# Hybrid gated-delta and gated-linear attention block with gated feed-forward

A Trainium2 kernel in Tile, and a series of changes to it. Each change is traced through the code, then its result is given.

The kernel streams its weights in granules: `fetch` starts the DMA of a granule's `raw` tile on A, `split` cuts it on A and V into a high and a low float32r part, and PE multiplies both parts into PSUM banks. `run_granules` drives this in a Python loop that at iteration i fetches granule i+3, splits granule i+2 after the first unit (after the sixth while `hooks` remain), and runs granule i's units. Side work such as the two attention branches, the norms and the re-layout of activations lives in generators that `tick` and `need` advance between matmul units, paced by a modelled clock. The up and gate projections use a seven-product block scheme whose operands `t_n2` prepares in tiles handed out by `places`. Tile orders reads and writes and assigns pool slots, while the code order inside `tc.manual_schedule()` sets what each engine is given next.

## The inputs

The reference program's inputs, by name, type and shape:

~~~text
x: float32 [1, 512, 2048]
meta_tokens: float32 [16, 2048]
attn_norm_w: float32 [1, 2048]
w_in: float32 [1, 2048, 7200]
gdn_conv_w: float32 [1, 4, 3072]
gdn_a_log: float32 [1, 8]
gdn_dt_bias: float32 [1, 8]
gdn_norm_w: float32 [1, 128]
gla_gate_w2: float32 [1, 16, 512]
gla_gate_b: float32 [1, 512]
gla_norm_w: float32 [1, 256]
w_out: float32 [1, 2048, 2048]
ffn_norm_w: float32 [1, 2048]
w_gate: float32 [1, 2048, 5632]
w_up: float32 [1, 2048, 5632]
w_down: float32 [1, 5632, 2048]
final_norm_w: float32 [2048]
~~~

## The kernel

This version passes the check below. Parts that the changes do not touch are left out, as marked.

~~~python
import math
from contextlib import ExitStack
import concourse.bass as bass
import concourse.tile as tile
from concourse import mybir
from concourse.masks import make_identity
from concourse._compat import with_exitstack
F32 = mybir.dt.float32
F32R = mybir.dt.float32r
I32 = mybir.dt.int32
AF = mybir.ActivationFunctionType
ALU = mybir.AluOpType
AX = mybir.AxisListType.X
PSUM = bass.MemoryType.PSUM
DRAM = bass.MemoryType.DRAM
P = 128
D = 2048
KT = D // P
NM = 16
T = 512
NT = T // P
L = NM + T
HL = L // 2
DFF = 5632
EPS = 1e-6
GH, DK = 8, 128
LH = 4
O_Q, O_K, O_V, O_Z, O_A = 0, 1024, 2048, 3072, 4096
O_LQ, O_LK, O_LV, O_LR, O_LO = 4112, 4624, 5136, 6160, 7184
NCH = 5
AR = 21
TB = 11
RAW = 2
WB = 3
DMA_NS = (500, 3500)
SEM_NS = 200
WARM = 9
ORDER = "q0 k0 a0 v0 q1 k1 v1 q2 k2 v2 q3 k3 v3 Q0 V0 V1 Q1 V2 V3 z0 z1 z2 z3 R0 R1 R2 R3"
ZC = 1
EAGER = 1
LATE = 3
SPARE = 2
LIM = 6500
SP_CONV = 2
SP_GLA = 2
SQ = 1
SG = 1
INV = 2
PTB = 8
UB = 3
T4 = 2
N2S = 24
KBLK = (12, 12, 10, 6, 4)
CS = [NM] + [P] * 4
CO = [0] + [NM + P * i for i in range(4)]
class Clock:
    now = 0.0
    last = None
    dma = 0.0
    chain = 0.0
class Paced:
    def __init__(self, eng, clock, fixed, rate):
        self.eng, self.clock, self.fixed, self.rate = eng, clock, fixed, rate
        self.end = 0.0
    def __getattr__(self, name):
        f, ck = getattr(self.eng, name), self.clock
        def issue(*args, **kw):
            out = kw.get("out", args[0] if args else None)
            if name == "dma_start":
                ck.dma = max(ck.dma + DMA_NS[0], ck.chain + DMA_NS[1])
            elif self.rate is None:
                n = math.prod(out.shape[1:])
                cost = n / 2.4 * (1 if kw.get("rhs", out).dtype == F32R else 4) + 4
                ck.now += cost
                ck.chain = max(ck.chain, ck.now) + SEM_NS
# ... lines 76 to 87 left out
):
    nc = tc.nc
    clock = Clock()
    V, A, G, PE, SP = (Paced(*a) for a in (
# ... lines 92 to 94 left out
    LN_EXP = "natural_log_exp_and_others"
    def pool(stack, name, **kw):
        return stack.enter_context(tc.tile_pool(name=name, bufs=kw.pop("bufs", 1), **kw))
    const = pool(ctx, "const")
    wp = pool(ctx, "wp")
    psD = pool(ctx, "psD", bufs=4, space=PSUM)
    psM = pool(ctx, "psM", bufs=4, space=PSUM)
    dram = pool(ctx, "dram", bufs=2, space=DRAM)
    sMx, sAr, sNB, sNA = ExitStack(), ExitStack(), ExitStack(), ExitStack()
    mx = pool(sMx, "mx")
    ar = pool(sAr, "ar", bufs=AR)
    npB = pool(sNB, "npB")
    npA = pool(sNA, "npA", side="right")
    def pd(name):
        return psD.tile([P, 512], F32, name=name, tag="d")
    def pm(name):
        return psM.tile([P, 512], F32, name=name, tag="m")
    live, promised = [0], [0]
    def ta(name, w=L):
        live[0] += 1
        return ar.tile([P, 536], F32, name=name, tag="a")[:, 0:w]
    def tb(name, dt=F32):
        return mx.tile([P, 2, P], dt, name=name, tag="b", bufs=TB)
    def two(ap):
        return ap.rearrange("p (h c) -> p h c", h=2)
    def flat(ap):
        return ap.rearrange("p a b -> p (a b)")
    tasks = []
    def tick():
        for t in list(tasks):
            if max(V.end, A.end) > clock.now + LIM:
                break
            if t[1] <= clock.now:
                step(t)
        clock.chain = clock.now
    def step(t):
        clock.chain = clock.now
        clock.dma = 0.0
        t[1] = math.inf
        try:
            t[1] = (next(t[0]) or 0) + max(clock.chain, clock.dma)
        except StopIteration:
            tasks.remove(t)
    def spawn(gen):
        tasks.append([gen, 0])
    def drain():
        while tasks:
            clock.now += 500
            tick()
    def need(ok):
        stop = clock.now + 1e6
        while not ok():
            assert clock.now < stop
            clock.now += 200
            tick()
    hooks = []
    flags = set()
    def until(f):
        while f not in flags:
            yield
    def free(n):
        live[0] -= n
    def room(n, spare):
        while live[0] + n > AR - spare:
            yield
    def room_now(n):
        promised[0] -= n
        need(lambda: live[0] + n <= AR)
    held = {}
    def acquire(tag, n=1):
        while held.get(tag, 0) >= n:
            yield
        held[tag] = held.get(tag, 0) + 1
    def release(tag):
        held[tag] -= 1
    granules = []
    state = {"dma": 0, "split": 0}
    def grow(i):
        while len(granules) <= i and jobs:
            next_job()
    def fetch(i, eng=A):
        grow(i)
        while state["dma"] <= min(i, len(granules) - 1):
            g = granules[state["dma"]]
            g["raw"] = wp.tile([P, g["kk"], g["cols"]], F32, name="raw", tag="raw", bufs=RAW)
            for ap, c in g["loads"]:
                eng.dma_start(out=g["raw"][:, :, c:c + ap.shape[-1]], in_=ap)
            state["dma"] += 1
    def split(i):
        grow(i)
        while state["split"] <= min(i, len(granules) - 1):
            fetch(state["split"])
            g = granules[state["split"]]
            state["split"] += 1
            raw = g.pop("raw")
            if "split" in g:
                g["w"] = g["split"](raw)
                continue
            last_split()
            h = wp.tile([P, g["kk"], g["cols"]], F32R, name="wh", tag="wh", bufs=WB)
            l = wp.tile([P, g["kk"], g["cols"]], F32R, name="wl", tag="wl", bufs=WB)
            A.copy(out=h, in_=raw)
            V.tensor_tensor(out=l, in0=raw, in1=h.bitcast(F32), op=ALU.subtract)
            g["w"] = (h, l)
    def run_granules(a, b):
        for i in range(a, b):
            g = granules[i]
            split(i + WB - 2)
            fetch(i + WB + RAW - 2)
            for n, u in enumerate(g["units"]):
                u(*g["w"])
                clock.chain = clock.now
                if n == (5 if hooks else 0):
                    split(i + WB - 1)
                if hooks:
                    hooks.pop(0)()
                else:
                    tick()
            split(i + WB - 1)
            g.pop("w", None)
            if g["after"]:
                g["after"]()
    A.preload_act_table_set(LN_EXP)
    ident = const.tile([P, P], F32, name="ident")
    make_identity(nc, ident)
    onesR = const.tile([P, P], F32R, name="onesR")
    ones = onesR.bitcast(F32)
    one_c = const.tile([P, 1], F32, name="one_c")
    V.memset(one_c, 1.0)
    V.tensor_copy(out=onesR, in_=one_c.to_broadcast([P, P]))
    eps_c = const.tile([P, 1], F32, name="eps_c")
    V.memset(eps_c, EPS)
    eps_q = const.tile([P, 1], F32, name="eps_q")
    V.memset(eps_q, EPS * DK)
    colA = const.tile([P, P], F32, name="colA")
    colB = const.tile([P, 8], F32, name="colB")
    rowsA, rowsB = mx.tile([P, P], F32, name="rowsA"), tb("rowsB")
    rowsB = flat(rowsB)[:, 0:P]
    mt = [mx.tile([P, 4, 2, P], F32, name="nt", tag="nt", bufs=2).rearrange("p a b c -> p (a b c)") for _ in range(2)]
# ... lines 234 to 241 left out
    tri = mx.tile([P, P], F32, name="tri")
    suR = mx.tile([P, P], F32R, name="suR")
    su = suR.bitcast(F32)
    hi64 = mx.tile([P, 1], F32, name="hi64")
    rowm = mx.tile([P, NCH], F32, name="rowm")
    bd32 = mx.tile([P, P], F32, name="bd32")
    lm = {s: mx.tile([P, 64], F32, name=f"lm{s}") for s in (1, 2, 4, 8, 16, 32, 64)}
    alog_b = mx.tile([P, GH], F32, name="alog_b")
    dtb_b = mx.tile([P, GH], F32, name="dtb_b")
    z64 = mx.tile([P, 2, P], F32, name="z64")
    z128 = mx.tile([P, 2, P], F32, name="z128")
    idd = dram.tile([33, 32], F32, name="idd", tag="idd", bufs=1)
    ntms = [mx.tile([32, 2, 32], F32, name=f"ntm{i}") for i in range(2)]
    def t_consts():
        G.affine_select(out=tri, in_=ones, pattern=[[1, P]], compare_op=ALU.is_ge, fill=0.0, base=0,
                        channel_multiplier=-1)
        G.tensor_tensor(out=suR, in0=ones, in1=tri, op=ALU.subtract)
        V.memset(hi64, 0.0)
        V.memset(hi64[64:128], 1.0)
# ... lines 261 to 266 left out
        def blocks(dst, step, w):
            n, m = dst.shape[1:]
            G.affine_select(out=dst, in_=ones[:, 0:n * m].rearrange("p (n m) -> p n m", m=m),
                            pattern=[[-step, n], [0, m]], compare_op=ALU.is_ge, fill=0.0, base=0, channel_multiplier=1)
            G.affine_select(out=dst, in_=dst, pattern=[[step, n], [0, m]], compare_op=ALU.is_ge, fill=0.0,
                            base=w - 1, channel_multiplier=-1)
# ... lines 273 to 289 left out
        flags.add("consts")
    def rstd_of(dst, ssq, n):
        A.activation(out=dst, in_=ssq, func=AF.Ln, bias=eps_c[0:ssq.shape[0]], scale=1.0 / n)
        A.activation(out=dst, in_=dst, func=AF.Exp, scale=-0.5)
# ... lines 294 to 305 left out
    nA = [npA.tile([P, 8, L], F32R, name=f"nA{i}") for i in range(2)]
    nB = [npB.tile([P, 8, L], F32R, name=f"nB{i}") for i in range(2)]
    def nk(k):
        return [(nA if k < 8 else nB)[i][:, k % 8, :] for i in range(2)]
    R1 = const.tile([P, L], F32, name="R1")
    xv = x.rearrange("b (t p) d -> p (b t) d", p=P)
    ssq = const.tile([P, NT, 4], F32, name="ssq")
    ssm4 = const.tile([NM, 4], F32, name="ssm4")
    ssm = const.tile([NM, 1], F32, name="ssm")
    rs4 = const.tile([P, NT], F32, name="rs4")
    xq = [[ta(f"x{g}_{t}", 512) for t in range(NT)] for g in range(4)]
    def load_x(g):
        for t in range(NT):
            SP.dma_start(out=xq[g][t], in_=xv[:, t, 512 * g:512 * g + 512])
# ... lines 320 to 332 left out
    def n_tile(k):
        ps = pm("xT")
        for t in range(NT):
            PE.transpose(out=ps[:, P * t:P * t + P], in_=xq[k // 4][t][:, P * (k % 4):P * (k % 4) + P],
                         identity=ident)
        h, l = nk(k)
        A.activation(out=h[:, NM:L], in_=ps, func=AF.Copy, scale=aw[:, k:k + 1])
        V.scalar_tensor_tensor(out=l[:, NM:L], in0=ps, scalar=aw[:, k:k + 1], in1=h[:, NM:L].bitcast(F32),
                               op0=ALU.mult, op1=ALU.subtract)
        n_done[0] = k + 1
    def junk():
        return mx.tile([P, L], F32, name="sg1", tag="sg1", bufs=SG)[:, 0:512]
    def x_sq(g, t):
        A.activation(out=junk(), in_=xq[g][t], func=AF.Square, accum_out=ssq[:, t, g:g + 1])
    def m_sq(g):
        A.activation(out=junk()[0:NM], in_=mt[g // 2][0:NM, 512 * (g % 2):512 * (g % 2) + 512], func=AF.Square,
                     accum_out=ssm4[:, g:g + 1])
    def t_norm():
        V.tensor_reduce(out=rs4, in_=ssq, axis=AX, op=ALU.add)
        V.tensor_reduce(out=ssm, in_=ssm4, axis=AX, op=ALU.add)
        rstd_of(rs4, rs4, D)
        rstd_of(ssm, ssm, D)
        yield
        yield from row_bcast((R1[:, 0:NM], ssm, mx.tile([P, L], F32, name="dg", tag="sg1", bufs=SG)),
                             (R1[:, NM:L], rs4, mx.tile([P, L], F32, name="dg", tag="sq", bufs=SQ)))
        flags.add("R1")
    w_in_v = w_in[0].rearrange("(k p) c -> p k c", p=P)
    def job(loads, evac, full=True, cols=256, mw=P, kk=4, after=None, mid=None, begin=None, hv=None):
        nct = max(1, cols // P)
        hv = hv or ([(0, HL), (HL, L)] if full else [(NM, L)])
        bank = {}
        def unit(ct, k, i):
            def f(wh, wl):
                if k == 0:
                    if ct == 0 and begin:
                        begin()
                    bank[ct] = [pd("dn") for _ in hv]
                w_h, w_l = (w[:, i, mw * ct:mw * ct + mw] for w in (wh, wl))
                need(lambda: k < n_done[0])
                n_h, n_l = nk(k)
                for lhs, mov, pi in ((w_h, n_h, 0), (w_h, n_l, 1), (w_l, n_h, 2)):
                    for hi, (a, b) in enumerate(hv):
                        mm(out=bank[ct][hi][0:mw, 0:b - a], lhsT=lhs, rhs=mov[:, a:b],
                           start=(k == 0 and pi == 0), stop=(k == KT - 1 and pi == 2))
                if k == KT - 1:
                    need(lambda: "R1" in flags)
                    for hi, (a, b) in enumerate(hv):
                        evac(ct, bank[ct][hi][0:mw, 0:b - a], a, b)
            return f
# ... lines 382 to 386 left out
    def r1_evac(dst):
        def ev(ct, ps, a, b):
            V.tensor_tensor(out=dst[ct][:, a:b], in0=ps, in1=R1[0:ps.shape[0], a:b], op=ALU.mult)
        return ev
    tokc = mx.tile([P, NCH, 32], F32, name="tokc")
    gT = mx.tile([P, NCH, GH], F32, name="gT")
    gTH = mx.tile([P, NCH, GH], F32R, name="gTH")
    gTL = mx.tile([P, NCH, GH], F32R, name="gTL")
    bT = mx.tile([P, NCH, GH], F32, name="bT")
    t1 = mx.tile([P, NCH, GH], F32, name="t1")
    t2 = mx.tile([P, NCH, GH], F32, name="t2")
    nea = mx.tile([P, GH], F32, name="nea")
    exg = mx.tile([P, 3, NCH, GH], F32, name="exg")
    neg_egc = mx.tile([P, NCH, GH], F32, name="neg_egc")
    abT = mx.tile([64, L], F32, name="abT")
    def ab_job():
        hv = [(0, HL), (HL, L)]
        bank = []
        def split_ab(raw):
            w = wp.tile([P, 8, 64], F32R, name="wab", tag="wh", bufs=WB)
            A.copy(out=w[:, :, 0:32], in_=raw)
            V.tensor_tensor(out=w[:, :, 32:64], in0=raw, in1=w[:, :, 0:32].bitcast(F32), op=ALU.subtract)
            return (w,)
        def unit(k):
            def f(w):
                if k == 0:
                    bank.extend(pd("dn") for _ in hv)
                n_h, n_l = nk(k)
                for rows, mov, first in ((32, n_l, False), (64, n_h, False)) if k else ((64, n_h, True), (32, n_l, False)):
                    for ps, (a, b) in zip(bank, hv):
                        mm(out=ps[0:rows, 0:HL], lhsT=w[:, k % 8, 0:rows], rhs=mov[:, a:b], start=first,
                           stop=(k == KT - 1 and rows == 64))
                if k == KT - 1:
                    for ps, (a, b) in zip(bank, hv):
                        V.tensor_tensor(out=abT[:, a:b], in0=ps[0:64, 0:HL], in1=R1[0:64, a:b], op=ALU.mult)
                    spawn(t_ab())
            return f
# ... lines 424 to 462 left out
    OM = [None] * 16
    mixd = dram.tile([KT, P, T], F32, name="mixd", tag="mixd", bufs=1)
    def sigmoid(dst, src):
        A.activation(out=dst, in_=src, func=AF.Exp, scale=-1.0)
        A.activation(out=dst, in_=dst, func=AF.Ln, bias=one_c)
        A.activation(out=dst, in_=dst, func=AF.Exp, scale=-1.0)
    def t_silu(t, w):
        yield from acquire("sg1", SG)
        sg = mx.tile([P, L], F32, name="sg1", tag="sg1", bufs=SG)[:, 0:w]
        sigmoid(sg, t)
        yield
        V.tensor_tensor(out=t, in0=t, in1=sg, op=ALU.mult)
        release("sg1")
    def squares(t, w):
        sH = mx.tile([P, L], F32R, name="sqH", tag="sqH", bufs=SQ)[:, 0:w]
        sL = mx.tile([P, L], F32R, name="sqL", tag="sqL", bufs=SQ)[:, 0:w]
        sq = mx.tile([P, L], F32, name="sq", tag="sq", bufs=SQ)[:, 0:w]
        A.activation(out=sq, in_=t, func=AF.Square)
        A.copy(out=sH, in_=sq)
        V.tensor_tensor(out=sL, in0=sq, in1=sH.bitcast(F32), op=ALU.subtract)
        return sq, (sH, sL)
    pres = {}
    def gdn_job(j, gi):
        def begin():
            room_now(2)
            pres[j, gi] = [ta("pre", L + 3) for _ in range(2)]
            for p_ in pres[j, gi]:
                G.memset(p_[:, 0:3], 0.0)
        def ev(ct, ps, a, b):
            V.tensor_tensor(out=pres[j, gi][ct][:, 3 + a:3 + b], in0=ps, in1=R1[:, a:b], op=ALU.mult)
# ... lines 493 to 531 left out
    def blk(ap, odd):
        return ap.rearrange("p h (a b c) -> p h a b c", a=2, b=2)[:, :, :, odd, :]
    def t_pair(j):
# ... lines 535 to 544 left out
        dn = dram.tile([34, 32, 32], F32, name="dn", tag="dn")
        dy = dram.tile([34, 33, 32], F32, name="dy", tag="dy")
        yield from acquire("nt", 2)
        nt = mx.tile([P, 4, 2, P], F32, name="nt", tag="nt", bufs=2)
        ntm = ntms[j % 2]
        PTs = []
        def decays(c):
            n = CS[c]
            g2 = []
            for gx in (gTH, gTL):
                t = tb("g2", F32R)
                G.tensor_tensor(out=t[0:n, :, 0:n], in0=tri[0:n, None, 0:n].to_broadcast([n, 2, n]),
                                in1=gx[0:n, c, hs:hs + 2].bitcast(F32).unsqueeze(2).to_broadcast([n, 2, n]),
                                op=ALU.mult)
                g2.append(t)
            return g2
        g2 = decays(0)
        yield
        for c in range(NCH):
# ... lines 564 to 595 left out
            if c > 0:
                pt = mx.tile([P, 2, P], F32, name="pt", tag="pt", bufs=PTB)
# ... lines 598 to 610 left out
        bl = mx.tile([102, 32, 32], F32, name="bl", tag="bl")
        y = mx.tile([102, 11, 32], F32, name="y", tag="y")
        tmp = mx.tile([102, 128], F32, name="tmp", tag="tmp")
# ... lines 614 to 634 left out
        yc = mx.tile([P, 8, 32], F32, name="yc", tag="yc")
        xc = mx.tile([P, 8, 32], F32, name="xc", tag="xc")
        ym = mx.tile([32, 2, 32], F32, name="ym", tag="ym")
# ... lines 638 to 643 left out
        S = mx.tile([P, 2, P], F32, name="S", tag="S")
        ready = {}
        def prepare(c):
            n, o = CS[c], CO[c]
            if c > 0:
                i = c - 1
                yx = mx.tile([P, 2, 320], F32, name="yx", tag="yx", bufs=2)
# ... lines 651 to 775 left out
    def gate_job(base, j, **kw):
        def begin():
            room_now(2)
            zss[base, j] = [ta("zt", T) for _ in range(2)]
        def ev(ct, ps, a, b):
            V.tensor_tensor(out=zss[base, j][ct], in0=ps, in1=R1[:, a:b], op=ALU.mult)
        kw.setdefault("after", lambda: flags.add(("z", base, j)))
        job([((O_Z if base == 0 else O_LR) + 256 * j, 256, 0)], ev, full=False, begin=begin, **kw)
# ... lines 784 to 798 left out
        def beginq():
            room_now(4)
            lqk[j] = [ta("lq", T) for _ in range(2)], [ta("lk") for _ in range(2)]
        def evq(ct, ps, a, b):
            V.scalar_tensor_tensor(out=lqk[j][0][ct], in0=ps, scalar=float(DK) ** -0.5, in1=R1[:, a:b],
                                   op0=ALU.mult, op1=ALU.mult)
        def evk(ct, ps, a, b):
            V.tensor_tensor(out=lqk[j][1][ct][:, a:b], in0=ps, in1=R1[:, a:b], op=ALU.mult)
        job([(O_LQ + 256 * j, 256, 0)], evq, full=False, begin=beginq)
        job([(O_LK + 256 * j, 256, 0)], evk, after=lambda: flags.add(("lk", j)))
    def gla_v_job(h):
        def begin():
            room_now(2)
            lvs[h] = [ta("lv") for _ in range(2)]
        def ev(ct, ps, a, b):
            V.tensor_tensor(out=lvs[h][ct][:, a:b], in0=ps, in1=R1[:, a:b], op=ALU.mult)
        job([(O_LV + 256 * h, 256, 0)], ev, begin=begin, after=lambda: flags.add(("lv", h)))
    def t_gla(h):
# ... lines 817 to 851 left out
        kst = mx.tile([P, 4, 2, P], F32, name="nt", tag="nt", bufs=2).rearrange("p a b c -> p (a b c)")
# ... lines 853 to 888 left out
        tot = mx.tile([P, 4], F32, name="tot", tag="tot", bufs=2)
# ... lines 890 to 903 left out
        def by_token(c):
            n, o = CS[c], CO[c]
            pt = pm("lT")
            for i, t in enumerate((k, v[0], v[1])):
                PE.transpose(out=pt[0:n, P * i:P * i + P], in_=t[:, o:o + n], identity=ident)
            kt, vf = flat(tb("lkt")), flat(tb("lvt"))
            A.copy(out=kt[0:n, 0:P], in_=pt[0:n, 0:P])
            A.copy(out=vf[0:n], in_=pt[0:n, P:3 * P])
            tok[c] = kt, vf
        S = flat(tb("lS"))
# ... lines 914 to 943 left out
    def mix_tile(k, pl, stage):
        h, l = (pl.tile([P, T], F32R, name=f"m{q}{k}") for q in "HL")
        SP.dma_start(out=stage, in_=mixd[k])
        def f():
            A.copy(out=h, in_=stage)
            V.tensor_tensor(out=l, in0=stage, in1=h.bitcast(F32), op=ALU.subtract)
            mH[k], mL[k] = h, l
        return f
    def mix_tiles(ks, pl, stage, done):
        pend = []
        ks = list(ks)
        while ks or pend:
            while ks and len(pend) < 3:
                k = ks.pop(0)
                pend.append((mix_tile(k, pl, stage()), clock.now + DMA_NS[1]))
                clock.dma = 0.0
            f, t = pend.pop(0)
            while clock.now < t:
                yield
            f()
            done()
            yield
    def low_done():
        sNA.close()
        mixA = hbox["mixA"] = pool(sMA, "mixA", side="right")
        def stage():
            return ta("mst", T)
        def t_mixA():
            yield from room(3, 0)
            yield from mix_tiles(range(8), mixA, stage, lambda: free(1))
        spawn(t_mixA())
    jobs = ORDER.split()
    tiles = dict(q=2, k=2, v=2, a=0, Q=4, V=2, z=2, R=2)
    def next_job():
        gates = [o for o in jobs if o[0] in "zR"]
        ready = [o for o in gates if (("scanned", int(o[1]), ZC) if o[0] == "z" else ("levels", int(o[1]))) in flags]
        others = [o for o in jobs if o[0] not in "zR"]
        if ready and len(ready) >= (EAGER if len(others) > LATE else 9):
            o = ready[0]
        elif others and (not ready or live[0] + promised[0] + tiles[others[0][0]] <= AR - SPARE):
            o = others[0]
        else:
            o = (ready or gates)[0]
        jobs.remove(o)
        promised[0] += tiles[o[0]]
# ... lines 989 to 999 left out
        if not jobs:
            state["in"] = len(granules)
            granules.extend(rest)
    w_out_v = w_out[0].rearrange("(k p) c -> p k c", p=P)
    hbox = {}
    def tok_major(banks, wv, kbase, ktot, cb, pairs, done, new, used=lambda k: None):
        for g in range(ktot // 2):
            def unit(t, i, g=g):
                def f(wh, wl):
                    k = 2 * g + i
                    if k == 0:
                        banks[t] = new()
                    ts = slice(P * t, P * t + P)
                    need(lambda: pairs(k))
                    hi, lo = pairs(k)
                    for pi, (lhs, mov) in enumerate(((hi, wh), (lo, wh), (hi, wl))):
                        mm(out=banks[t], lhsT=lhs[:, ts], rhs=mov[:, i, :],
                           start=(k == 0 and pi == 0), stop=(k == ktot - 1 and pi == 2))
                    if t == NT - 1:
                        used(k)
                    if k == ktot - 1:
                        done(t, cb, banks[t])
                return f
            granules.append(dict(
                loads=[(wv[:, kbase + 2 * g:kbase + 2 * g + 2, 512 * cb:512 * cb + 512], 0)], kk=2, cols=512,
                units=[unit(t, i) for t in range(NT) for i in range(2)], after=None))
    places = []
    def place():
        pl, tag = places.pop(0)
        return pl.tile([P, T], F32R, name="pl", tag=tag), (pl, tag)
    def t_places(n):
        while len(places) < n:
            yield
    def wo_used(k):
        places.extend([(mix_pool(k), f"m{q}{k}") for q in "HL"])
    ssh = const.tile([P, NT, 4], F32, name="ssh")
    s1c = const.tile([P, NT], F32, name="s1c")
    r2c = const.tile([P, NT], F32, name="r2c")
    R2 = R1[:, 0:T]
    hd = dram.tile([P, NT, D], F32, name="hd", tag="hd", bufs=1)
    def junk2():
        return hbox["st"].tile([P, T], F32, name="jk", tag="jk", bufs=3)
    def wo_done(t, cb, ps):
        need(lambda: ("h", cb) in flags)
        hv = hbox["h"][cb][:, t, :]
        V.tensor_tensor(out=hv, in0=hv, in1=ps, op=ALU.add)
        A.activation(out=junk2(), in_=hv, func=AF.Square, accum_out=ssh[:, t, cb:cb + 1])
    def t_h(cb):
        h = hbox["h"][cb] = hbox["up"].tile([P, NT, T], F32, name="h", tag="h", bufs=2)
        for i in range(0, NT, 2):
            A.dma_start(out=h[:, i:i + 2, :], in_=xv[:, i:i + 2, T * cb:T * cb + T])
            yield
        flags.add(("h", cb))
    B = [None] * (KT // 2)
    def t_scale():
        s = s1c
        rstd_of(s, ssh[:, :, 0], T)
        dg = hbox["dg"] = hbox["up"].tile([P, NT, P], F32, name="dgs", tag="dgs")
        V.tensor_tensor(out=dg, in0=ident[:, None, :].to_broadcast([P, NT, P]),
                        in1=s.unsqueeze(2).to_broadcast([P, NT, P]), op=ALU.mult)
        yield
    def t_n2(cb):
        h = hbox["h"][cb]
        yield from acquire("n2")
        yield
        if cb == 0:
            yield from t_scale()
        for j in (2 * cb, 2 * cb + 1):
            bt = hbox["up"].tile([P, 4, 256], F32, name="bt", tag="t4", bufs=T4)
            for i in range(2):
                k = 2 * j + i
                ps = pm("hT")
                c = 128 * (k % 4)
                for t in range(NT):
                    mm(out=ps[:, P * t:P * t + P], lhsT=h[:, t, c:c + P], rhs=hbox["dg"][:, t, :], start=True, stop=True)
                A.activation(out=bt[:, 2 * i:2 * i + 2, :], in_=ps, func=AF.Copy, scale=fw[:, k:k + 1])
            b12, b11, b22, b21 = (bt[:, i, :] for i in range(4))
            yield
            rt = hbox["up"].tile([P, 4, 256], F32, name="rt", tag="t4", bufs=T4)
            q, r1, r2, r3 = (rt[:, i, :] for i in range(4))
            V.tensor_tensor(out=r1, in0=b11, in1=b12, op=ALU.subtract)
            V.tensor_tensor(out=r2, in0=b22, in1=r1, op=ALU.subtract)
            V.tensor_tensor(out=q, in0=b21, in1=r2, op=ALU.subtract)
            V.scalar_tensor_tensor(out=r3, in0=b22, scalar=-1.0, in1=b12, op0=ALU.mult, op1=ALU.subtract)
            yield from t_places(7)
            pl = [place() for _ in range(7)]
            todo = list(zip(pl, (b11, b21, b22, q, r1, r2, r3)))
            for part in (todo[:3], todo[3:]):
                for (p_, _), src in part:
                    A.copy(out=p_[:, 0:256], in_=src)
                for (p_, _), src in part:
                    V.tensor_tensor(out=p_[:, 256:512], in0=src, in1=p_[:, 0:256].bitcast(F32), op=ALU.subtract)
                yield
            B[j] = pl
        SP.dma_start(out=hd[:, :, T * cb:T * cb + T], in_=h)
        release("n2")
        if cb < 2:
            yield from t_h(cb + 2)
        if cb == 3:
            V.tensor_reduce(out=r2c, in_=ssh, axis=AX, op=ALU.add)
            rstd_of(r2c, r2c, D)
            V.reciprocal(out=s1c, in_=s1c)
            V.tensor_tensor(out=r2c, in0=r2c, in1=s1c, op=ALU.mult)
            yield
            yield from row_bcast((R2, r2c, junk2()))
            flags.add("R2")
    for cb in range(4):
        tok_major({}, w_out_v, 0, KT, cb, lambda k: mH[k] and (mH[k], mL[k]), wo_done, lambda: pd("wo"),
                  wo_used if cb == 3 else lambda k: None)
    n_wo = len(granules)
    w_gate_v = w_gate[0].rearrange("(k p) c -> p k c", p=P)
    w_up_v = w_up[0].rearrange("(k p) c -> p k c", p=P)
    w_dn_v = w_down[0].rearrange("(k p) c -> p k c", p=P)
    KD = DFF // P
    NU = DFF // 128
    actd = dram.tile([KD, P, T], F32, name="actd", tag="actd", bufs=1)
    late = []
    def between():
        if late:
            late.pop(0)()
    def last_split():
        f = hbox.pop("split", None)
        if f:
            f()
    def split_up(raw):
        r = raw.rearrange("p (j q) (m c) -> p j (q m) c", q=2, m=2)
        a21, a11, a22, a12 = (r[:, :, i, :] for i in range(4))
        up = hbox["up"]
        ah = up.tile([P, 2, 3, P], F32R, name="ah", tag="ah", bufs=UB)
        al = up.tile([P, 2, 3, P], F32R, name="al", tag="al", bufs=UB)
        sh = wp.tile([P, 2, 4, P], F32R, name="sh", tag="wh", bufs=WB)
        sl = wp.tile([P, 2, 4, P], F32R, name="sl", tag="wl", bufs=WB)
        s = up.tile([P, 2, 4, P], F32, name="us", tag="us", bufs=2)
        A.copy(out=ah, in_=r[:, :, 1:4, :])
        V.tensor_tensor(out=s[:, :, 0:2, :], in0=r[:, :, 1:3, :], in1=r[:, :, 0:1, :].to_broadcast([P, 2, 2, P]),
                        op=ALU.subtract)
        between()
        V.tensor_tensor(out=al, in0=r[:, :, 1:4, :], in1=ah.bitcast(F32), op=ALU.subtract)
        V.tensor_tensor(out=s[:, :, 2, :], in0=s[:, :, 1, :], in1=a11, op=ALU.add)
        between()
        last_split()
        V.tensor_tensor(out=s[:, :, 3, :], in0=a12, in1=s[:, :, 2, :], op=ALU.subtract)
        between()
        A.copy(out=sh, in_=s)
        hbox["split"] = lambda: V.tensor_tensor(out=sl, in0=s, in1=sh.bitcast(F32), op=ALU.subtract)
        return [[(ah[:, j, i, :], al[:, j, i, :]) for i in range(3)]
                + [(sh[:, j, i, :], sl[:, j, i, :]) for i in range(4)] for j in range(2)],
    PRODUCTS = (((5, 5), (2, 1)), ((3, 6), (4, 4)), ((1, 3), (6, 2)), ((0, 0),))
    sgs = {}
    def up_block(n):
        banks = []
        wv, c0 = (w_gate_v, w_up_v)[n % 2], 256 * (n // 2)
        def evac():
            def two_(ps):
                return ps.rearrange("p (a b) -> p a b", a=2)
            if n % 2 == 0:
                need(lambda: "R2" in flags)
                sgs[0] = hbox["up"].tile([P, 2, 4, 256], F32, name="cu", tag="h", bufs=2)
            cu = sgs[0][:, n % 2]
            p1 = hbox["up"].tile([P, 1, 256], F32, name="p1", tag="p1")
            ba, bb, bc, bd = banks
            A.copy(out=p1[:, 0, :], in_=bd[:, 0:256])
            yield
            V.tensor_tensor(out=cu[:, 0:4:3, :], in0=p1.to_broadcast([P, 2, 256]), in1=two_(ba), op=ALU.add)
            yield
            V.tensor_tensor(out=cu[:, 1:3, :], in0=cu[:, 0:1, :].to_broadcast([P, 2, 256]), in1=two_(bb), op=ALU.add)
            yield
            V.tensor_tensor(out=cu[:, 0, :], in0=cu[:, 1, :], in1=bb[:, 256:512], op=ALU.add)
            V.tensor_tensor(out=cu[:, 1:3, :], in0=cu[:, 1:3, :], in1=two_(bc), op=ALU.add)
            yield
            cu = cu.rearrange("p (m h) c -> p m (h c)", m=2)
            if n % 2 == 0:
                V.tensor_tensor(out=cu, in0=cu, in1=R2.unsqueeze(1).to_broadcast([P, 2, T]), op=ALU.mult)
                A.activation(out=cu, in_=cu, func=AF.Silu)
                if n == NU - 2:
                    A.preload_act_table_set(LN_EXP)
            else:
                V.tensor_tensor(out=cu, in0=cu, in1=sgs[0][:, 0].rearrange("p (m h) c -> p m (h c)", m=2), op=ALU.mult)
                SP.dma_start(out=actd[n - 1:n + 1].rearrange("k p t -> p k t"), in_=cu)
            yield
        def at_end():
            steps = evac()
            late.extend([lambda: next(steps)] * 5)
        for g in range(4):
            def unit(i, b, g=g):
                def f(w):
                    j = 2 * g + i
                    if j == 0:
                        if n == 1 and b == 0:
                            need(lambda: "R2" in flags)
                        banks.append((pd if n % 2 == 0 else pm)("ub"))
                    need(lambda: B[j])
                    for half, (wi, bi) in enumerate(PRODUCTS[b]):
                        (wh, wl), x_ = w[i][wi], B[j][bi][0]
                        out = banks[b][:, 256 * half:256 * half + 256]
                        for pi, (lhs, mov) in enumerate(((wh, x_[:, 0:256]), (wh, x_[:, 256:512]), (wl, x_[:, 0:256]))):
                            mm(out=out, lhsT=lhs, rhs=mov, start=(j == 0 and half == 0 and pi == 0),
                               stop=(j == KT // 2 - 1 and half == len(PRODUCTS[b]) - 1 and pi == 2))
                    if n == NU - 1 and b == 3:
                        places.extend(p_ for _, p_ in B[j])
                return f
            granules.append(dict(
                loads=[(wv[:, 4 * g:4 * g + 4, c0:c0 + 256], 0)], kk=4, cols=256, split=split_up,
                units=[unit(i, b) for i in range(2) for b in range(4)],
                after=at_end if g == 3 else None))
    for n in range(NU):
        up_block(n)
    n_up = len(granules)
    ssf = const.tile([P, NT, 4], F32, name="ssf")
    rf = const.tile([P, NT], F32, name="rf")
    ov = out.rearrange("b (t p) d -> p (b t) d", p=P)
    acts = {}
    lw = {}
    def dn_done(t, cb, ps):
        need(lambda: "h" in flags)
        hv = hbox["hf"][:, t, 512 * cb:512 * cb + 512]
        V.scalar_tensor_tensor(out=hv, in0=ps, scalar=r2c[:, t:t + 1], in1=hv, op0=ALU.mult, op1=ALU.add)
    def dn_last(t, cb, ps):
        h, fwb = hbox["hf"], hbox["fwb"]
        dn_done(t, cb, ps)
        hv = h[:, t, 512 * cb:512 * cb + 512]
        A.activation(out=junk2(), in_=hv, func=AF.Square, accum_out=ssf[:, t, cb:cb + 1])
        r = rf[:, t:t + 1]
        if cb == 3:
            V.tensor_reduce(out=r, in_=ssf[:, t, :], axis=AX, op=ALU.add)
            rstd_of(r, r, D)
        V.tensor_tensor(out=hv, in0=hv, in1=fwb[:, 512 * cb:512 * cb + 512], op=ALU.mult)
        if cb == 3:
            for c, eng in ((0, V), (1, A), (2, V), (3, A)):
                hv = h[:, t, 512 * c:512 * c + 512]
                if eng is V:
                    V.tensor_scalar(out=hv, in0=hv, scalar1=r, scalar2=None, op0=ALU.mult)
                else:
                    A.activation(out=hv, in_=hv, func=AF.Copy, scale=r)
                SP.dma_start(out=ov[:, t, 512 * c:512 * c + 512], in_=hv)
    def t_stream(what):
        pend = []
        what = list(what)
        while what or pend:
            while what and len(pend) < 3:
                src, dst, key = what.pop(0)
                raw = junk2()
                A.dma_start(out=raw, in_=src)
                pend.append((raw, dst, key, clock.now + DMA_NS[1]))
                clock.dma = 0.0
            raw, dst, key, t = pend.pop(0)
            while clock.now < t:
                yield
            yield from t_places(2)
            (h, ph), (l, pl) = place(), place()
            A.copy(out=h, in_=raw)
            V.tensor_tensor(out=l, in0=raw, in1=h.bitcast(F32), op=ALU.subtract)
            dst[key] = h, l, ph, pl
            yield
    kb = [sum(KBLK[:i]) for i in range(len(KBLK) + 1)]
    LK = kb[-2]
    for k0, k1 in zip(kb[:-2], kb[1:-1]):
        def used(k, k0=k0):
            places.extend(acts[k0 + k][2:])
        for cb in range(4):
            tok_major({}, w_dn_v, k0, k1 - k0, cb, lambda k, k0=k0: (k0 + k in acts) and acts[k0 + k][0:2], dn_done,
                      lambda: pd("dwn"), used if cb == 3 else lambda k: None)
    def run_last():
        for t in range(NT):
            ts = slice(P * t, P * t + P)
            for cb in range(4):
                ps = pm("dwn")
                for k in range(LK, KD):
                    wh, wl = lw[k, cb][0:2]
                    hi, lo = acts[k][0:2]
                    for pi, (lhs, mov) in enumerate(((hi, wh), (lo, wh), (hi, wl))):
                        mm(out=ps, lhsT=lhs[:, ts], rhs=mov, start=(k == LK and pi == 0),
                           stop=(k == KD - 1 and pi == 2))
                dn_last(t, cb, ps)
    rest = granules[:]
    granules.clear()
    with tc.manual_schedule():
        load_x(0)
        fetch(0, SP)
        load_x(1)
        fetch(1, SP)
        load_x(2)
        load_x(3)
        warm = pm("warm")
        ones_w = mx.tile([P, L], F32R, name="ones_w", tag="sqH", bufs=SQ)[:, 0:512]
        V.tensor_copy(out=ones_w, in_=one_c.to_broadcast([P, 512]))
        for _ in range(WARM):
            mm(out=warm, lhsT=onesR, rhs=ones_w, start=True, stop=True)
        clock.now = clock.chain = 0.0
        cps = pm("cps")
        PE.transpose(out=cps[:, 0:P], in_=rowsA, identity=ident)
        V.tensor_copy(out=colA, in_=cps[:, 0:P])
        for k in range(2):
            n_tile(k)
        split(0)
        n_meta()
        for k in range(2, 4):
            n_tile(k)
        squares_left = [lambda g=g, t=t: x_sq(g, t) for g in range(4) for t in range(NT)]
        squares_left[8:8] = [lambda g=g: m_sq(g) for g in range(4)]
        for k in range(4, KT):
            hooks.append(lambda k=k: n_tile(k))
            hooks.append(lambda n=2 if k < 12 else 1: [squares_left.pop(0)() for _ in range(n) if squares_left])
        def start():
            while squares_left:
                squares_left.pop(0)()
            free(16)
            for t in [t_norm(), t_consts()] + [t_pair(j) for j in range(4)]:
                spawn(t)
            tick()
# ... lines 1310 to 1312 left out
        i = 0
        while jobs or i < state["in"]:
            run_granules(i, i + 1)
            i += 1
        n_in = state["in"]
        run_granules(n_in, n_in + 1)
        drain()
        sNB.close()
        sAr.close()
        sMx.close()
        n2p = pool(sH, "n2p")
        hbox["st"] = pool(sH, "st")
        mixB = pool(sH, "mixB")
        sU = ExitStack()
        hbox["up"] = pool(sU, "up")
        hbox["h"] = {}
        places.extend((n2p, f"n{i}") for i in range(N2S))
        def t_mixB():
            yield from mix_tiles(range(8, KT), mixB, junk2, lambda: None)
            yield from t_h(0)
            yield 5000
            yield from t_h(1)
        mix_pool = lambda k: hbox["mixA"] if k < 8 else mixB
        spawn(t_mixB())
        for cb in range(4):
            run_granules(n_in + max(1, 8 * cb), n_in + 8 * cb + 8)
            spawn(t_n2(cb))
        run_granules(n_in + n_wo, n_in + n_up - 4)
        spawn(t_stream([(actd[k], acts, k) for k in range(LK)]
                       + [(actd[k], acts, k) for k in range(LK, KD)]
# ... lines 1343 to 1346 left out
        sU.close()
        dp = pool(sH, "dp")
        h = hbox["hf"] = dp.tile([P, NT, D], F32, name="hf")
        fwb = hbox["fwb"] = dp.tile([P, D], F32, name="fwb")
        def t_hf():
            for cb in range(4):
                A.dma_start(out=h[:, :, 512 * cb:512 * cb + 512], in_=hd[:, :, 512 * cb:512 * cb + 512])
                yield
            flags.add("h")
            A.dma_start(out=fwb, in_=final_w.partition_broadcast(P))
        spawn(t_hf())
        run_granules(n_in + n_up, len(granules))
        drain()
        run_last()
        sH.close()
        sMA.close()
_INS = ['x', 'meta_tokens', 'attn_norm_w', 'w_in', 'gdn_conv_w', 'gdn_a_log', 'gdn_dt_bias', 'gdn_norm_w',
        'gla_gate_w2', 'gla_gate_b', 'gla_norm_w', 'w_out', 'ffn_norm_w', 'w_gate', 'w_up', 'w_down',
        'final_norm_w']
_OUTS = [((1, T, D), 'float32')]
def kernel(**inputs):
# ... lines 1368 to 1374 left out
    for name in _INS:
        a = _np.ascontiguousarray(inputs[name])
        arrays[f"in_{name}_dram"] = a
        args.append(nc.dram_tensor(f"in_{name}_dram", a.shape, _mybir.dt.from_np(a.dtype), kind="ExternalInput").ap())
    for i, (shape, dtype) in enumerate(_OUTS):
        dt = _mybir.dt.from_np(_np.dtype(dtype))
        args.append(nc.dram_tensor(f"out_{i}_dram", shape, dt, kind="ExternalOutput").ap())
    with _tile.TileContext(nc) as tc:
        tile_block(tc, *args)
    r = _run(nc, [arrays], core_ids=[0])
    got = tuple(r.results[0][f"out_{i}_dram"] for i in range(len(_OUTS)))
    return got[0]
~~~

## The check

Each version is built for the chip and then run in the instruction-level simulator with its race detector on. The run must end, and the outputs must be finite and agree with the reference within bounds. A version can fail by a data race (a PSUM bank conflict among them), a semaphore race, a deadlock, NaN or inf, wrong values, a read of memory that it has not written, or a refusal by the build. The simulator fills memory that was never written with NaN and refuses most reads of bytes that still belong to an earlier tile. Tile gives a tile its slot at its first write; tiles of one tag take their slots in the order in which the code first writes them, while other ready work may be reordered; a deadlock over slots is found when the kernel is built.

## Change 1, to the kernel above

~~~diff
--- before.py
+++ after.py
@@ -48,8 +48,7 @@
 INV = 2
 PTB = 8
 UB = 3
-T4 = 2
-N2S = 24
+N2S = 20
 KBLK = (12, 12, 10, 6, 4)
 CS = [NM] + [P] * 4
 CO = [0] + [NM + P * i for i in range(4)]
@@ -176,7 +175,8 @@
         grow(i)
         while state["dma"] <= min(i, len(granules) - 1):
             g = granules[state["dma"]]
-            g["raw"] = wp.tile([P, g["kk"], g["cols"]], F32, name="raw", tag="raw", bufs=RAW)
+            pl, tag, n = g.get("place", (None, "raw", RAW))
+            g["raw"] = (pl or wp).tile([P, g["kk"], g["cols"]], F32, name="raw", tag=tag, bufs=n)
             for ap, c in g["loads"]:
                 eng.dma_start(out=g["raw"][:, :, c:c + ap.shape[-1]], in_=ap)
             state["dma"] += 1
@@ -1041,14 +1041,15 @@
         return hbox["st"].tile([P, T], F32, name="jk", tag="jk", bufs=3)
     def wo_done(t, cb, ps):
         need(lambda: ("h", cb) in flags)
-        hv = hbox["h"][cb][:, t, :]
+        hv = hbox["h"][cb][t]
         V.tensor_tensor(out=hv, in0=hv, in1=ps, op=ALU.add)
         A.activation(out=junk2(), in_=hv, func=AF.Square, accum_out=ssh[:, t, cb:cb + 1])
     def t_h(cb):
-        h = hbox["h"][cb] = hbox["up"].tile([P, NT, T], F32, name="h", tag="h", bufs=2)
-        for i in range(0, NT, 2):
-            A.dma_start(out=h[:, i:i + 2, :], in_=xv[:, i:i + 2, T * cb:T * cb + T])
-            yield
+        h = hbox["h"][cb] = [hbox["hq"].tile([P, T], F32, name="h", tag=f"h{cb % 2}{t}") for t in range(NT)]
+        for t in range(NT):
+            A.dma_start(out=h[t], in_=xv[:, t, T * cb:T * cb + T])
+            if t % 2:
+                yield
         flags.add(("h", cb))
     B = [None] * (KT // 2)
     def t_scale():
@@ -1065,17 +1066,17 @@
         if cb == 0:
             yield from t_scale()
         for j in (2 * cb, 2 * cb + 1):
-            bt = hbox["up"].tile([P, 4, 256], F32, name="bt", tag="t4", bufs=T4)
+            bt = hbox["up"].tile([P, 4, 256], F32, name="bt", tag="t4", bufs=2)
             for i in range(2):
                 k = 2 * j + i
                 ps = pm("hT")
                 c = 128 * (k % 4)
                 for t in range(NT):
-                    mm(out=ps[:, P * t:P * t + P], lhsT=h[:, t, c:c + P], rhs=hbox["dg"][:, t, :], start=True, stop=True)
+                    mm(out=ps[:, P * t:P * t + P], lhsT=h[t][:, c:c + P], rhs=hbox["dg"][:, t, :], start=True, stop=True)
                 A.activation(out=bt[:, 2 * i:2 * i + 2, :], in_=ps, func=AF.Copy, scale=fw[:, k:k + 1])
             b12, b11, b22, b21 = (bt[:, i, :] for i in range(4))
             yield
-            rt = hbox["up"].tile([P, 4, 256], F32, name="rt", tag="t4", bufs=T4)
+            rt = hbox["up"].tile([P, 4, 256], F32, name="rt", tag="t4", bufs=2)
             q, r1, r2, r3 = (rt[:, i, :] for i in range(4))
             V.tensor_tensor(out=r1, in0=b11, in1=b12, op=ALU.subtract)
             V.tensor_tensor(out=r2, in0=b22, in1=r1, op=ALU.subtract)
@@ -1091,7 +1092,10 @@
                     V.tensor_tensor(out=p_[:, 256:512], in0=src, in1=p_[:, 0:256].bitcast(F32), op=ALU.subtract)
                 yield
             B[j] = pl
-        SP.dma_start(out=hd[:, :, T * cb:T * cb + T], in_=h)
+        for t in range(NT):
+            SP.dma_start(out=hd[:, t, T * cb:T * cb + T], in_=h[t])
+        if cb >= 2:
+            places.extend((hbox["hq"], f"h{cb % 2}{t}") for t in range(NT))
         release("n2")
         if cb < 2:
             yield from t_h(cb + 2)
@@ -1134,14 +1138,16 @@
         V.tensor_tensor(out=s[:, :, 0:2, :], in0=r[:, :, 1:3, :], in1=r[:, :, 0:1, :].to_broadcast([P, 2, 2, P]),
                         op=ALU.subtract)
         between()
-        V.tensor_tensor(out=al, in0=r[:, :, 1:4, :], in1=ah.bitcast(F32), op=ALU.subtract)
+        last_split()
+        between()
         V.tensor_tensor(out=s[:, :, 2, :], in0=s[:, :, 1, :], in1=a11, op=ALU.add)
         between()
-        last_split()
         V.tensor_tensor(out=s[:, :, 3, :], in0=a12, in1=s[:, :, 2, :], op=ALU.subtract)
-        between()
         A.copy(out=sh, in_=s)
-        hbox["split"] = lambda: V.tensor_tensor(out=sl, in0=s, in1=sh.bitcast(F32), op=ALU.subtract)
+        def low():
+            V.tensor_tensor(out=al, in0=r[:, :, 1:4, :], in1=ah.bitcast(F32), op=ALU.subtract)
+            V.tensor_tensor(out=sl, in0=s, in1=sh.bitcast(F32), op=ALU.subtract)
+        hbox["split"] = low
         return [[(ah[:, j, i, :], al[:, j, i, :]) for i in range(3)]
                 + [(sh[:, j, i, :], sl[:, j, i, :]) for i in range(4)] for j in range(2)],
     PRODUCTS = (((5, 5), (2, 1)), ((3, 6), (4, 4)), ((1, 3), (6, 2)), ((0, 0),))
@@ -1154,8 +1160,8 @@
                 return ps.rearrange("p (a b) -> p a b", a=2)
             if n % 2 == 0:
                 need(lambda: "R2" in flags)
-                sgs[0] = hbox["up"].tile([P, 2, 4, 256], F32, name="cu", tag="h", bufs=2)
-            cu = sgs[0][:, n % 2]
+                sgs[0] = hbox["up"].tile([P, 4, 256], F32, name="sg", tag="t4", bufs=2)
+            cu = sgs[0] if n % 2 == 0 else hbox["up"].tile([P, 4, 256], F32, name="up", tag="t4", bufs=2)
             p1 = hbox["up"].tile([P, 1, 256], F32, name="p1", tag="p1")
             ba, bb, bc, bd = banks
             A.copy(out=p1[:, 0, :], in_=bd[:, 0:256])
@@ -1174,7 +1180,7 @@
                 if n == NU - 2:
                     A.preload_act_table_set(LN_EXP)
             else:
-                V.tensor_tensor(out=cu, in0=cu, in1=sgs[0][:, 0].rearrange("p (m h) c -> p m (h c)", m=2), op=ALU.mult)
+                V.tensor_tensor(out=cu, in0=cu, in1=sgs[0].rearrange("p (m h) c -> p m (h c)", m=2), op=ALU.mult)
                 SP.dma_start(out=actd[n - 1:n + 1].rearrange("k p t -> p k t"), in_=cu)
             yield
         def at_end():
@@ -1204,6 +1210,7 @@
                 after=at_end if g == 3 else None))
     for n in range(NU):
         up_block(n)
+    up_granules = granules[n_wo:]
     n_up = len(granules)
     ssf = const.tile([P, NT, 4], F32, name="ssf")
     rf = const.tile([P, NT], F32, name="rf")
@@ -1323,9 +1330,12 @@
         n2p = pool(sH, "n2p")
         hbox["st"] = pool(sH, "st")
         mixB = pool(sH, "mixB")
+        hbox["hq"] = pool(sH, "hq")
         sU = ExitStack()
         hbox["up"] = pool(sU, "up")
         hbox["h"] = {}
+        for g in up_granules[2::3]:
+            g["place"] = (hbox["up"], "raw", 1)
         places.extend((n2p, f"n{i}") for i in range(N2S))
         def t_mixB():
             yield from mix_tiles(range(8, KT), mixB, junk2, lambda: None)
~~~

The change splits `h` into per-token-block tiles in `hq`, lets later operands reuse them, moves gate/up results to `t4`, sends every third up granule's `raw` to `up`, and defers the `al` subtraction into `low`. Two things are to be checked: whether each `raw` slot's last reader is issued before the fetch that reuses it, and whether each `hq` tile's last reader precedes its reuse through `places`.

`up_granules[2::3]` gives every third up granule the single `raw` slot of `up`; the others share the two of `wp`. From the fourth on, an up granule inherits the slot of the one three before it. Iteration i fetches i+3, so it inherits from i, whose `low` was issued in the split of i+1 during iteration i-1. Numbering up granules 0 to 175, the first down fetch, in iteration 173, does precede `low` of 174, whose `wp` slot it takes. On V, only work whose operands were issued before that DMA stands ahead of that read in the split of 175, and A copied `ah` and `sh` one iteration before. V therefore reaches it while A waits. The second down granule, fetched in iteration 174, takes the slot of 175, whose `low` is issued by the `last_split()` that opens the first down granule's split, equally free of A.

The last reader of `h[t]` is the `SP.dma_start` into `hd`, after the `mm` calls. `places.extend((hbox["hq"], f"h{cb % 2}{t}") for t in range(NT))` and `yield from t_h(cb + 2)` both follow it, so reuse comes after every reader. Supply is 20 + 32 from `wo_used` + 4 = 56, eight times seven.

Verdict: it passes the check.

Result: the version passed the check.

## Change 2, on top of change 1

~~~diff
--- before.py
+++ after.py
@@ -201,6 +201,8 @@
             g = granules[i]
             split(i + WB - 2)
             fetch(i + WB + RAW - 2)
+            if len(granules) > state["dma"] and granules[state["dma"]].get("ahead") and state["dma"] == i + WB + RAW - 1:
+                fetch(state["dma"])
             for n, u in enumerate(g["units"]):
                 u(*g["w"])
                 clock.chain = clock.now
@@ -1205,7 +1207,7 @@
                         places.extend(p_ for _, p_ in B[j])
                 return f
             granules.append(dict(
-                loads=[(wv[:, 4 * g:4 * g + 4, c0:c0 + 256], 0)], kk=4, cols=256, split=split_up,
+                loads=[(wv[:, 4 * g:4 * g + 4, c0:c0 + 256], 0)], kk=4, cols=256, split=split_up, ahead=True,
                 units=[unit(i, b) for i in range(2) for b in range(4)],
                 after=at_end if g == 3 else None))
     for n in range(NU):
~~~

The change marks the up-projection granules `ahead` and lets `run_granules` issue one further weight fetch before a granule's units run. Two things are to be checked: whether the `raw` slot that the further fetch takes has had all its readers issued, the deferred subtraction in `low` included, and whether `state["dma"]` stays consistent with the later `fetch` and `split` calls.

The 32 `w_out` granules come first; number them 0 to 31 and the first up granule 32. In iteration 28 `fetch(i + WB + RAW - 2)` loads 31, which leaves `state["dma"]` at 32, equal to `i + WB + RAW - 1`. Granule 32 is `ahead`, so it is fetched too. Being up index 0, it lies outside `up_granules[2::3]` and takes `wp` tag `raw`, whose two slots hold 30 and 31. Splitting has reached 29, and no `low` exists yet.

`state["dma"]` itself stays consistent: it moves to 33, and the following `fetch` calls start there.

The slot closes a circle. The DMA of 32 is issued on A and waits for 30's slot; the Trainium skill (DMA: Bandwidth & Descriptors) has such a wait held on the issuing sequencer. Granule 30 is freed by `A.copy(out=h, in_=raw)` and the V subtraction needing `h`, both issued after the first unit. The copy stands behind the DMA on A, so three tiles contend for two slots. Up fetches from index 3 on would also precede the `low` of the granule whose slot they take, but those come later.

Verdict: it deadlocks.

Result: the version deadlocked.

~~~text
DeadlockException: Deadlock detected!
Tile raw_10447 (needed by I-10448, InstDMACopy from kernel.py::80) is waiting for a slot of tag 'raw' (without tag= or offset=, a tile's tag is its name) of pool 'wp' (bufs=2); all of that tag's slots are held by raw_10407, raw_10445.
If the tiles on a line above must be live at the same time, raise bufs= for their tag or give some of them another tag.
  line 1394, in kernel: with _tile.TileContext(nc) as tc:
~~~

## Change 3, to the kernel above

~~~diff
--- before.py
+++ after.py
@@ -176,7 +176,8 @@
         grow(i)
         while state["dma"] <= min(i, len(granules) - 1):
             g = granules[state["dma"]]
-            g["raw"] = wp.tile([P, g["kk"], g["cols"]], F32, name="raw", tag="raw", bufs=RAW)
+            pl, tag, n = g.get("place", (None, "raw", RAW))
+            g["raw"] = (pl or wp).tile([P, g["kk"], g["cols"]], F32, name="raw", tag=tag, bufs=n)
             for ap, c in g["loads"]:
                 eng.dma_start(out=g["raw"][:, :, c:c + ap.shape[-1]], in_=ap)
             state["dma"] += 1
@@ -201,6 +202,8 @@
             g = granules[i]
             split(i + WB - 2)
             fetch(i + WB + RAW - 2)
+            if len(granules) > state["dma"] and granules[state["dma"]].get("ahead") and state["dma"] == i + WB + RAW - 1:
+                fetch(state["dma"])
             for n, u in enumerate(g["units"]):
                 u(*g["w"])
                 clock.chain = clock.now
@@ -1199,11 +1202,12 @@
                         places.extend(p_ for _, p_ in B[j])
                 return f
             granules.append(dict(
-                loads=[(wv[:, 4 * g:4 * g + 4, c0:c0 + 256], 0)], kk=4, cols=256, split=split_up,
+                loads=[(wv[:, 4 * g:4 * g + 4, c0:c0 + 256], 0)], kk=4, cols=256, split=split_up, ahead=True,
                 units=[unit(i, b) for i in range(2) for b in range(4)],
                 after=at_end if g == 3 else None))
     for n in range(NU):
         up_block(n)
+    up_granules = granules[n_wo:]
     n_up = len(granules)
     ssf = const.tile([P, NT, 4], F32, name="ssf")
     rf = const.tile([P, NT], F32, name="rf")
~~~

The change lets `fetch` place `raw` by an optional `place` key, marks up-projection granules `ahead` so that `run_granules` fetches one granule further, and records `up_granules`. Two things are to be checked: whether the slot each further `raw` load takes has had all its previous tile's readers issued, and whether the pool, tag and slot count chosen in `fetch` suit every granule.

Only up granules carry `ahead`. Number the 32 `w_out` granules 0 to 31 and the first up granule 32. At the start of iteration 28, splitting has reached 29 and `fetch(i + WB + RAW - 2)` loads 31, so `state["dma"]` is 32, equal to 28 + 3 + 2 - 1, and granule 32 is fetched at once. The `raw` tiles of 30 and 31 are both unsplit; the readers of 30 are issued by `split(i + WB - 1)`, after the first unit.

`g.get("place", (None, "raw", RAW))` always yields its default, since no line sets `place` and `up_granules` is never used. Every granule therefore draws on `wp` tag `raw` with two slots, and 30 and 31 hold both.

The DMA of 32 is started on A and needs 30's slot. The Trainium skill (DMA: Bandwidth & Descriptors) places such a wait on the issuing sequencer, before dispatch. Freeing 30 takes `A.copy(out=h, in_=raw)`, queued on A behind that DMA, and the V subtraction, which needs `h`. The DMA waits for the copy and the copy for the DMA: three tiles, two slots.

Verdict: it deadlocks.

Result: the version deadlocked.

~~~text
DeadlockException: Deadlock detected!
Tile raw_10469 (needed by I-10470, InstDMACopy from kernel.py::81) is waiting for a slot of tag 'raw' (without tag= or offset=, a tile's tag is its name) of pool 'wp' (bufs=2); all of that tag's slots are held by raw_10416, raw_10467.
If the tiles on a line above must be live at the same time, raise bufs= for their tag or give some of them another tag.
  line 1386, in kernel: with _tile.TileContext(nc) as tc:
~~~
